# Rescheduling of the Fourier-weight staging DMAs and of the attention-preparation steps inside the gates stage

A Trainium2 kernel in raw Bass, reviewed for correctness before it was run.

## The reference

~~~python
import jax, jax.numpy as jnp
from jax import lax
import numpy as np
import math, functools
D_MODEL = 1024
BATCH = 1
SEQ = 1024
DEPTH = 1
GRID_W = 64
CTX_LEN = 256
N_FOURIER_GROUPS = 4
FOURIER_GROUP_W = 128
FOURIER_W = N_FOURIER_GROUPS * FOURIER_GROUP_W
N_HEADS = 8
QK_NOPE = 64
QK_ROPE = 32
HEAD_QK = QK_NOPE + QK_ROPE
V_DIM = 64
Q_LORA = 256
KV_LORA = 128
MLA_W = N_HEADS * V_DIM
N_BRANCH = 2
D_FF = 4 * D_MODEL
D_IN = FOURIER_W + Q_LORA + KV_LORA + QK_ROPE + N_BRANCH * D_MODEL
ROPE_THETA = 10000.0
Q_BLOCK = 128
EPS = 1e-6
def rmsnorm(x, g):
    xf = x.astype(jnp.float32)
    y = xf * lax.rsqrt(jnp.mean(xf * xf, axis=-1, keepdims=True) + EPS)
    return (y * g.astype(jnp.float32)).astype(x.dtype)
def modulate(h, shift, scale):
    return h * (1 + scale) + shift
def axial_rope_tables(n):
    rows = n // GRID_W
    row = jnp.repeat(jnp.arange(rows, dtype=jnp.float32), GRID_W)
    col = jnp.tile(jnp.arange(GRID_W, dtype=jnp.float32), rows)
    n_freq = QK_ROPE // 4
    freqs = ROPE_THETA ** (-jnp.arange(n_freq, dtype=jnp.float32) / n_freq)
    ang_r = row[:, None] * freqs[None, :]
    ang_c = col[:, None] * freqs[None, :]
    ang = jnp.concatenate([ang_r, ang_r, ang_c, ang_c], axis=-1)
    return jnp.cos(ang), jnp.sin(ang)
def apply_rope(x, cos, sin):
    a1, a2, b1, b2 = jnp.split(x, 4, axis=-1)
    rot = jnp.concatenate([-a2, a1, -b2, b1], axis=-1)
    return x * cos[None, :, None, :].astype(x.dtype) + rot * sin[None, :, None, :].astype(x.dtype)
def split_proj(p):
    o1 = FOURIER_W
    o2 = o1 + Q_LORA
    o3 = o2 + KV_LORA
    o4 = o3 + QK_ROPE
    return p[..., :o1], p[..., o1:o2], p[..., o2:o3], p[..., o3:o4], p[..., o4:]
def fourier_mix(f):
    B, N, _ = f.shape
    fg = f.reshape(B, N, N_FOURIER_GROUPS, FOURIER_GROUP_W).astype(jnp.float32)
    y = jnp.fft.fft2(fg, axes=(1, 3), norm="ortho").real
    return y.reshape(B, N, FOURIER_W).astype(f.dtype)
def mla_kv(kv_lat, k_rope, kv_norm_g, w_kvb, k_gain, rope):
    B, N, _ = kv_lat.shape
    kv = (rmsnorm(kv_lat, kv_norm_g) @ w_kvb).reshape(B, N, N_HEADS, QK_NOPE + V_DIM)
    k_nope, v = kv[..., :QK_NOPE], kv[..., QK_NOPE:]
    k_r = jnp.broadcast_to(k_rope[:, :, None, :], (B, N, N_HEADS, QK_ROPE))
    k = rmsnorm(jnp.concatenate([k_nope, k_r], axis=-1), k_gain)
    if rope is not None:
        k = jnp.concatenate([k[..., :QK_NOPE], apply_rope(k[..., QK_NOPE:], *rope)], axis=-1)
    return k, v
def mla_q(q_lat, q_norm_g, w_qb, q_gain, rope):
    B, N, _ = q_lat.shape
    q = (rmsnorm(q_lat, q_norm_g) @ w_qb).reshape(B, N, N_HEADS, HEAD_QK)
    q = rmsnorm(q, q_gain)
    if rope is not None:
        q = jnp.concatenate([q[..., :QK_NOPE], apply_rope(q[..., QK_NOPE:], *rope)], axis=-1)
    return q
def latent_attention(q, k_all, v_all):
    B, S, H, Dh = q.shape
    nb = S // Q_BLOCK
    qb = q.reshape(B, nb, Q_BLOCK, H, Dh).transpose(1, 0, 2, 3, 4)
    scale = HEAD_QK ** -0.5
    def one_block(qblk):
        s = jnp.einsum('bqhd,bkhd->bhqk', qblk, k_all, preferred_element_type=jnp.float32) * scale
        p = jax.nn.softmax(s, axis=-1).astype(v_all.dtype)
        return jnp.einsum('bhqk,bkhd->bqhd', p, v_all)
    o = lax.map(one_block, qb)
    return o.transpose(1, 0, 2, 3, 4).reshape(B, S, H * V_DIM)
def context_attention(q, k, v):
    B, N = q.shape[0], q.shape[1]
    s = jnp.einsum('bqhd,bkhd->bhqk', q, k, preferred_element_type=jnp.float32) * (HEAD_QK ** -0.5)
    p = jax.nn.softmax(s, axis=-1).astype(v.dtype)
    return jnp.einsum('bhqk,bkhd->bqhd', p, v).reshape(B, N, N_HEADS * V_DIM)
def merge_branches(f_mix, att, gates, w_fourier, w_mla_o, b_gate, w_out):
    g = jax.nn.sigmoid(gates + b_gate)
    g_f, g_a = g[..., :D_MODEL], g[..., D_MODEL:]
    y = g_f * (f_mix @ w_fourier) + g_a * (att @ w_mla_o)
    return y @ w_out
def sq_relu_mlp(h, w_up, w_down):
    return jnp.square(jax.nn.relu(h @ w_up)) @ w_down
def first_inputs(seed: int = 0) -> dict:
    key = jax.random.key(seed)
    ks = jax.random.split(key, 24)
    D, L = D_MODEL, DEPTH
    def w(k, shape, fan_in, mult=1.0):
        return jax.random.normal(k, shape, jnp.float32) * (mult * fan_in ** -0.5)
    def gain(k, shape):
        return 1.0 + 0.05 * jax.random.normal(k, shape, jnp.float32)
    return {
        "x": jax.random.normal(ks[0], (BATCH, SEQ, D), jnp.float32),
        "c": jax.random.normal(ks[1], (BATCH, D), jnp.float32),
        "ctx": jax.random.normal(ks[2], (BATCH, CTX_LEN, D), jnp.float32),
        "c_ctx": jax.random.normal(ks[3], (D,), jnp.float32),
        "ada_w": w(ks[4], (L, D, 6 * D), D, 0.5),
        "ada_b": 0.02 * jax.random.normal(ks[5], (L, 6 * D), jnp.float32),
        "norm1_g": gain(ks[6], (L, D)),
        "norm2_g": gain(ks[7], (L, D)),
        "w_in": w(ks[8], (L, D, D_IN), D),
        "b_gate": 0.02 * jax.random.normal(ks[9], (L, N_BRANCH * D), jnp.float32),
        "w_fourier": w(ks[10], (L, FOURIER_W, D), FOURIER_W),
        "q_norm_g": gain(ks[11], (L, Q_LORA)),
        "w_qb": w(ks[12], (L, Q_LORA, N_HEADS * HEAD_QK), Q_LORA),
        "kv_norm_g": gain(ks[13], (L, KV_LORA)),
        "w_kvb": w(ks[14], (L, KV_LORA, N_HEADS * (QK_NOPE + V_DIM)), KV_LORA),
        "q_gain": gain(ks[15], (L, HEAD_QK)),
        "k_gain": gain(ks[16], (L, HEAD_QK)),
        "w_mla_o": w(ks[17], (L, MLA_W, D), MLA_W),
        "w_out": w(ks[18], (L, D, D), D),
        "w_up": w(ks[19], (L, D, D_FF), D),
        "w_down": w(ks[20], (L, D_FF, D), D_FF),
    }
def first_block(x, c, ctx, c_ctx, ada_w, ada_b, norm1_g, norm2_g, w_in, b_gate, w_fourier, q_norm_g, w_qb,
              kv_norm_g, w_kvb, q_gain, k_gain, w_mla_o, w_out, w_up, w_down):
    rope = axial_rope_tables(x.shape[1])
    for l in range(DEPTH):
        last = l == DEPTH - 1
        mod_x = jax.nn.silu(c) @ ada_w[l] + ada_b[l]
        sh1, sc1, g1, sh2, sc2, g2 = jnp.split(mod_x[:, None, :], 6, axis=-1)
        mod_c = jax.nn.silu(c_ctx) @ ada_w[l] + ada_b[l]
        csh1, csc1, cg1, csh2, csc2, cg2 = jnp.split(mod_c, 6, axis=-1)
        hc = modulate(rmsnorm(ctx, norm1_g[l]), csh1, csc1)
        pc = hc @ w_in[l]
        fc, qlc, kvlc, krc, gc = split_proj(pc)
        kc, vc = mla_kv(kvlc, krc, kv_norm_g[l], w_kvb[l], k_gain[l], None)
        hx = modulate(rmsnorm(x, norm1_g[l]), sh1, sc1)
        px = hx @ w_in[l]
        fx, qlx, kvlx, krx, gx = split_proj(px)
        kx, vx = mla_kv(kvlx, krx, kv_norm_g[l], w_kvb[l], k_gain[l], rope)
        qx = mla_q(qlx, q_norm_g[l], w_qb[l], q_gain[l], rope)
        att_x = latent_attention(qx, jnp.concatenate([kx, kc], axis=1), jnp.concatenate([vx, vc], axis=1))
        y_x = merge_branches(fourier_mix(fx), att_x, gx, w_fourier[l], w_mla_o[l], b_gate[l], w_out[l])
        if not last:
            qc = mla_q(qlc, q_norm_g[l], w_qb[l], q_gain[l], None)
            att_c = context_attention(qc, kc, vc)
            y_c = merge_branches(fourier_mix(fc), att_c, gc, w_fourier[l], w_mla_o[l], b_gate[l], w_out[l])
            ctx = ctx + cg1 * y_c
            hc2 = modulate(rmsnorm(ctx, norm2_g[l]), csh2, csc2)
            ctx = ctx + cg2 * sq_relu_mlp(hc2, w_up[l], w_down[l])
        x = x + g1 * y_x
        h2 = modulate(rmsnorm(x, norm2_g[l]), sh2, sc2)
        x = x + g2 * sq_relu_mlp(h2, w_up[l], w_down[l])
    return x
DEPTH_2 = 2
N_MEM = 256
D_MAIN = D_MODEL
N_POOL_GROUPS = 4
POOL_WINDOWS = (2, 4, 8, 16)
POOL_GROUP = D_MAIN // N_POOL_GROUPS
FOX_HEADS = 16
FOX_HEAD_DIM = D_MAIN // FOX_HEADS
MEM_HEADS = 4
MEM_HEAD_DIM = 128
D_MEM = MEM_HEADS * MEM_HEAD_DIM
D_MIX = D_MAIN + D_MEM
D_IN_2 = 2 * D_MIX
N_A = DEPTH_2 // 2
N_B = DEPTH_2 - N_A
ALPHA = (2 * DEPTH_2) ** 0.25
BETA = (8 * DEPTH_2) ** -0.25
LN_EPS = 1e-5
def layer_norm(x, g, b):
    xf = x.astype(jnp.float32)
    mu = jnp.mean(xf, axis=-1, keepdims=True)
    var = jnp.mean(jnp.square(xf - mu), axis=-1, keepdims=True)
    y = (xf - mu) * lax.rsqrt(var + LN_EPS) * g.astype(jnp.float32) + b.astype(jnp.float32)
    return y.astype(x.dtype)
def causal_multiscale_pool(u, pool_w, pool_scale):
    B, S, _ = u.shape
    ug = u.reshape(B, S, N_POOL_GROUPS, POOL_GROUP)
    cs = jnp.cumsum(ug.astype(jnp.float32), axis=1)
    cs = jnp.pad(cs, ((0, 0), (1, 0), (0, 0), (0, 0)))
    t = jnp.arange(S)
    outs = []
    for gi, w in enumerate(POOL_WINDOWS):
        c = cs[:, :, gi]
        upper = c[:, 1:]
        lower = jnp.concatenate(
            [jnp.zeros((B, w - 1, POOL_GROUP), jnp.float32), c[:, :S + 1 - w]], axis=1)
        count = jnp.minimum(t + 1, w).astype(jnp.float32)[None, :, None]
        outs.append((upper - lower) / count - ug[:, :, gi].astype(jnp.float32))
    pm = jnp.stack(outs, axis=2).astype(u.dtype)
    mixed = jnp.einsum('bsgc,gcd->bsgd', pm, pool_w)
    return mixed.reshape(B, S, D_MAIN) * pool_scale
def shared_kv(x, w_kv_shared, b_forget):
    B, S, _ = x.shape
    h = x @ w_kv_shared
    k = h[..., :D_MAIN].reshape(B, S, FOX_HEADS, FOX_HEAD_DIM)
    v = h[..., D_MAIN:2 * D_MAIN].reshape(B, S, FOX_HEADS, FOX_HEAD_DIM)
    f_logit = h[..., 2 * D_MAIN:].astype(jnp.float32) + b_forget.astype(jnp.float32)
    log_f = jax.nn.log_sigmoid(f_logit)
    cum = jnp.cumsum(log_f, axis=1)
    return k, v, cum
def forgetting_attention(u, k, v, cum):
    B, S, _ = u.shape
    q = u.reshape(B, S, FOX_HEADS, FOX_HEAD_DIM)
    nb = S // Q_BLOCK
    qb = q.reshape(B, nb, Q_BLOCK, FOX_HEADS, FOX_HEAD_DIM).transpose(1, 0, 2, 3, 4)
    cb = cum.reshape(B, nb, Q_BLOCK, FOX_HEADS).transpose(1, 0, 3, 2)
    cum_k = cum.transpose(0, 2, 1)
    starts = jnp.arange(nb) * Q_BLOCK
    kpos = jnp.arange(S)
    scale = FOX_HEAD_DIM ** -0.5
    def block(args):
        qi, ci, s0 = args
        logits = jnp.einsum('bqhd,bkhd->bhqk', qi, k,
                            preferred_element_type=jnp.float32) * scale
        logits = logits + (ci[..., :, None] - cum_k[:, :, None, :])
        qpos = s0 + jnp.arange(Q_BLOCK)
        mask = kpos[None, :] <= qpos[:, None]
        logits = jnp.where(mask[None, None], logits, -jnp.inf)
        p = jax.nn.softmax(logits, axis=-1)
        return jnp.einsum('bhqk,bkhd->bqhd', p.astype(v.dtype), v)
    out = lax.map(block, (qb, cb, starts))
    return out.transpose(1, 0, 2, 3, 4).reshape(B, S, D_MAIN)
def memory_attention(q_mem, mem, w_mem_kv):
    B, S, _ = q_mem.shape
    M = mem.shape[1]
    mkv = mem @ w_mem_kv
    mk = mkv[..., :D_MEM].reshape(B, M, MEM_HEADS, MEM_HEAD_DIM)
    mv = mkv[..., D_MEM:].reshape(B, M, MEM_HEADS, MEM_HEAD_DIM)
    q = q_mem.reshape(B, S, MEM_HEADS, MEM_HEAD_DIM)
    logits = jnp.einsum('bshd,bmhd->bhsm', q, mk,
                        preferred_element_type=jnp.float32) * (MEM_HEAD_DIM ** -0.5)
    p = jax.nn.softmax(logits, axis=-1)
    return jnp.einsum('bhsm,bmhd->bshd', p.astype(mv.dtype), mv).reshape(B, S, D_MEM)
def mixer_sublayer(x, mem, w_in, w_mem_kv, w_out, main_fn):
    h = x @ w_in
    u_main = h[..., :D_MAIN]
    q_mem = h[..., D_MAIN:D_MIX]
    g_main = h[..., D_MIX:D_MIX + D_MAIN]
    g_mem = h[..., D_MIX + D_MAIN:]
    y_main = main_fn(u_main)
    y_mem = memory_attention(q_mem, mem, w_mem_kv)
    y = jnp.concatenate([y_main * jax.nn.silu(g_main), y_mem * jax.nn.silu(g_mem)], axis=-1)
    return y @ w_out
def second_inputs(seed: int = 0) -> dict:
    key = jax.random.key(seed)
    ks = jax.random.split(key, 12)
    x = jax.random.normal(ks[0], (BATCH, SEQ, D_MODEL), jnp.float32)
    mem = jax.random.normal(ks[1], (BATCH, N_MEM, D_MODEL), jnp.float32)
    w_in = jax.random.normal(ks[2], (DEPTH_2, D_MODEL, D_IN_2), jnp.float32) * D_MODEL ** -0.5
    w_mem_kv = jax.random.normal(ks[3], (DEPTH_2, D_MODEL, 2 * D_MEM), jnp.float32) * D_MODEL ** -0.5
    w_out = jax.random.normal(ks[4], (DEPTH_2, D_MIX, D_MODEL), jnp.float32) * (D_MIX ** -0.5 * BETA)
    ln_g = 1.0 + 0.02 * jax.random.normal(ks[5], (DEPTH_2, D_MODEL), jnp.float32)
    ln_b = 0.02 * jax.random.normal(ks[6], (DEPTH_2, D_MODEL), jnp.float32)
    pool_w = jax.random.normal(ks[7], (N_A, N_POOL_GROUPS, POOL_GROUP, POOL_GROUP), jnp.float32) * POOL_GROUP ** -0.5
    pool_scale = 1.0 + 0.1 * jax.random.normal(ks[8], (N_A, D_MAIN), jnp.float32)
    w_kv_shared = jax.random.normal(ks[9], (D_MODEL, 2 * D_MAIN + FOX_HEADS), jnp.float32) * D_MODEL ** -0.5
    b_forget = jax.random.uniform(ks[10], (FOX_HEADS,), jnp.float32, 1.0, 5.0)
    return {"x": x, "mem": mem, "w_in": w_in, "w_mem_kv": w_mem_kv, "w_out": w_out,
            "ln_g": ln_g, "ln_b": ln_b, "pool_w": pool_w, "pool_scale": pool_scale,
            "w_kv_shared": w_kv_shared, "b_forget": b_forget}
def second_block(x, mem, w_in, w_mem_kv, w_out, ln_g, ln_b, pool_w, pool_scale,
              w_kv_shared, b_forget):
    k_sh = v_sh = cum_sh = None
    for layer in range(DEPTH_2):
        if layer < N_A:
            main_fn = functools.partial(causal_multiscale_pool,
                                        pool_w=pool_w[layer], pool_scale=pool_scale[layer])
        else:
            if layer == N_A:
                k_sh, v_sh, cum_sh = shared_kv(x, w_kv_shared, b_forget)
            main_fn = functools.partial(forgetting_attention, k=k_sh, v=v_sh, cum=cum_sh)
        y = mixer_sublayer(x, mem, w_in[layer], w_mem_kv[layer], w_out[layer], main_fn)
        x = layer_norm(ALPHA * x + y, ln_g[layer], ln_b[layer])
    return x
def setup_inputs(seed=0):
    out = dict(first_inputs(seed))
    for name, value in second_inputs(seed + 1).items():
        if name != "x":
            out[name + "_2"] = value
    return out
def reference(
    x, c, ctx, c_ctx, ada_w, ada_b, norm1_g, norm2_g, w_in, b_gate, w_fourier, q_norm_g, w_qb,
    kv_norm_g, w_kvb, q_gain, k_gain, w_mla_o, w_out, w_up, w_down, mem_2, w_in_2, w_mem_kv_2,
    w_out_2, ln_g_2, ln_b_2, pool_w_2, pool_scale_2, w_kv_shared_2, b_forget_2,
):
    x = first_block(
        x, c, ctx, c_ctx, ada_w, ada_b, norm1_g, norm2_g, w_in, b_gate, w_fourier, q_norm_g,
        w_qb, kv_norm_g, w_kvb, q_gain, k_gain, w_mla_o, w_out, w_up, w_down,
    )
    return second_block(
        x, mem_2, w_in_2, w_mem_kv_2, w_out_2, ln_g_2, ln_b_2, pool_w_2, pool_scale_2,
        w_kv_shared_2, b_forget_2,
    )
_drawn_inputs = setup_inputs
def setup_inputs(seed=0):
    import zlib
    import numpy as np
    out = dict(_drawn_inputs(seed))
    spreads = {}
    factors = {'ctx': 8.0,
     'c_ctx': 6.529,
     'norm1_g': 7.826,
     'b_gate': 8.0,
     'q_norm_g': 8.0,
     'w_qb': 3.868,
     'kv_norm_g': 8.0,
     'q_gain': 8.0,
     'k_gain': 8.0,
     'mem_2': 3.037,
     'w_mem_kv_2': 2.868,
     'pool_scale_2': 3.3}
    for name, (base, spread) in spreads.items():
        noise = np.random.default_rng([zlib.crc32(name.encode()), seed]).standard_normal(out[name].shape)
        drawn = base * np.exp(spread * noise) if base else spread * noise
        out[name] = __import__('jax').numpy.asarray(drawn.astype(out[name].dtype))
    for name, factor in factors.items():
        out[name] = (out[name] * factor).astype(out[name].dtype)
    return out
~~~

## The kernel before

This version passed the check below.

Parts that the change does not touch are left out, as marked.

~~~python
import math
from contextlib import ExitStack
import concourse.bass as bass
import numpy as np
from concourse import mybir
ALU = mybir.AluOpType
ACT = mybir.ActivationFunctionType
AXX = mybir.AxisListType.X
F = mybir.dt.float32
R = mybir.dt.float32r
P = 128
T = 1024
CTX = 256
KEYS = T + CTX
D = 1024
KT = D // P
HALF = 512
PW = 1024
NH, NOPE, ROPE, VD = 8, 64, 32, 64
QK = NOPE + ROPE
FW = 512
NG = 4
QL = 256
FF = 4 * D
FOX = 16
MH = 4
MIX = D + MH * P
MT = MIX // P
EPS, LN_EPS = 1e-6, 1e-5
ALPHA = 4 ** 0.25
LEAD = 4
SPLIT_LEAD = 2
COLS = {}
# ... lines 34 to 38 left out
NCOLS = _n
PANELS = (("lat", 4), ("f", 4), ("gates", 20), ("dft", 8), ("merge", 8), ("wout", 24),
          ("mlp", 64), ("pool", 21), ("mem1", 7), ("out1", 12), ("foxv", 4), ("forget", 1), ("foxw", 4), ("fox", 25), ("mem2", 7), ("out2", 12))
P0 = {}
_n = 0
for _name, _w in PANELS:
    P0[_name] = _n
    _n += _w
STREAM_GAP = 25
NP = _n + STREAM_GAP
NPAN = dict(PANELS)
TILES = (("lat", 4), ("gates", 16), ("merge", 16), ("wout", 8), ("mlp", 64), ("pool", 25),
         ("mem1", 7), ("out1", 8), ("mem2", 7), ("out2", 8))
T0 = {}
_n = 0
for _name, _w in TILES:
    T0[_name] = _n
    _n += _w
SHUFFLE = [(i + 8) % 16 + 16 * (i // 16) for i in range(32)]
def kq_panel(h):
    return 0 if h == 0 else 2 + 3 * ((h - 1) // 2) + (0 if h % 2 else 2)
def gate_panel(i):
    return 1 if i == 0 else 3 * i
def half_panel(kind, x):
    return {"kq": kq_panel, "gate": gate_panel, "mq": lambda _: 24}[kind](x)
def projections(h):
    i = h // 2
    if h == FOX - 1:
        return [("mq", 0, 0), ("mq", 0, 1)]
    if h % 2 == 0:
        return [("kq", h + 1, 0), ("kq", h + 1, 1)] + ([("gate", i + 1, 0)] if i < 7 else [])
    return [("gate", i + 1, 1), ("kq", h + 1, 0), ("kq", h + 1, 1)] if i < 7 else []
def first_chunk(qt):
    return qt if qt < 4 else 2 * qt - 4
def chunks_of(qt):
    return 1 if qt < 4 else 2
CHUNKS = 12
PREP = ([("q", i) for i in range(4)] + [("rope", i) for i in range(2)] + [("k", i) for i in range(4)] + [("kctx", 0)] +
        [("v", i) for i in range(5)])
SQUARES = 11
SUMS, ROWS, COLUMNS, STEP0, STEPS = 10, 22, 30, 42, 5
ROWS_MADE, COLUMNS_MADE = (1, 3, 5, 7), (2, 4, 6, 8)
X_PARTS = ((0, 2, "x_loaded"), (2, 5, "x_half"), (5, 8, "wf_moved"))
DFT_AT = 57
WAVES = ("C", "S", "C", "S", "C", "S", "C", "S")
DFT_ORDER = (("P", 0), ("P", 1), ("P", 2), ("P", 3), ("C", 0), ("P", 4), ("P", 5), ("S", 0), ("P", 6), ("P", 7),
             ("C", 1), ("S", 1), ("C", 2), ("S", 2), ("C", 3), ("S", 3))
P_BANK = (4, 5, 6, 7, 0, 1, 0, 1)
HIGH = ("d", "p0", "p1", "p2", "p3", "p4", "p5", "p6", "p7", "w64", "y10", "y11", "row", "e0", "e1", "y20", "y21", "c", "ce0", "ce1") + tuple(f"f{t}" for t in range(8))
LOW = ("d", "m0", "m1", "m2", "p0", "p1", "p2", "ze", "p3", "p4", "p5", "p6", "p7", "w64", "wm", "wp", "y10", "y11", "e", "y20", "y21", "c", "ce") + tuple(f"{x}{t}" for t in range(8) for x in "nsg")
STAGED = 73 * 16
def made_high(name):
    return HIGH.index(name) + 1
def made_low(name):
    return LOW.index(name) + 1
def gate_place(t):
    return t + 2 * (t >= 2) + 2 * (t >= 8)
def gate_panels(t):
    return gate_place(t) + 1 + 2 * (t in (0, 1, 6, 7))
def tiles_by(n):
    return (STEP0 + STEPS * n) // 8
def stored_by(n):
    return sum(16 if PREP[m][0] == "v" else 32 for m in range(n % 2, n + 1, 2))
FILL = (4, 4, 5, 3, 2, 1, 2, 1, 1, 1)
FILL_LAST = (3, 3, 3, 3, 2, 2, 0, 0, 0, 0)
VORDER = (tuple(range(8)), (2, 3, 4, 5, 6, 7, 0, 1))
POOL_TILES = [("u", 0, 0), ("u", 0, 1), ("gate", 0, 0), ("gate", 0, 1)]
for _g in range(1, 4):
    POOL_TILES += [("u", _g, 0), ("u", _g, 1), ("mix", _g - 1, 0), ("mix", _g - 1, 1), ("gate", _g, 0), ("gate", _g, 1)]
POOL_TILES += [("mq", 0, 0), ("mix", 3, 0), ("mix", 3, 1)]
POOL_PANELS = [t for t in POOL_TILES if t[0] != "mix" or t[2] == 0]
def pool_panel(kind, g, t):
    return POOL_PANELS.index((kind, g, 0 if kind == "mix" else t))
MEM_TILES = (("q", 1), ("gate", 0), ("q", 2), ("q", 3), ("gate", 1), ("gate", 2), ("gate", 3))
PAIRS = 16
FIRST = (2, 4)
WOUT = [("w", t) for t in range(3)]
for _t in range(5):
    WOUT += [("m", 2 * _t), ("m", 2 * _t + 1), ("w", _t + 3)]
WOUT += [("m", _m) for _m in range(10, 16)]
def memory_panel(m):
    return ("keys" if m % 8 < 4 else "values", m // 8, m % 4)
def mem_place(kind, h):
    return 4 * (h // 2) + h % 2 + (2 if kind == "gate" else 0)
def mem_tiles_by(l, u):
    return [t for t in range(7) if 3 * (u - 1) + FIRST[l] < 8 * t + 7 <= 3 * u + FIRST[l]]
ORDER = ["lat", "f", "gates", "dft", "mla", "merge", "wout", "mlp", "pool", "mem1", "out1", "forget", "fox", "mem2", "out2"]
def build(nc, d, out, upto=99, dbg=None):
    ctx = ExitStack()
    with ctx:
        def sb(name, shape, dt=F):
            return ctx.enter_context(nc.sbuf_tensor(name, shape, dt))
        raw = [sb(f"raw{i}", [P, PW]) for i in range(2)]
        whi = [sb(f"whi{i}", [P, PW], R) for i in range(2)]
        wlo = [sb(f"wlo{i}", [P, PW], R) for i in range(2)]
        onesf = sb("onesf", [P, P])
        onesr = sb("onesr", [P, P], R)
        ident = sb("ident", [P, P])
        cols = sb("cols", [P, NCOLS])
        modx, modc = sb("modx", [P, 48]), sb("modc", [P, 16])
# ... lines 139 to 161 left out
        ZONE = 160 * 1024
# ... lines 163 to 176 left out
        XT = at("XT", 64, [P, KT, T])
        CT = at("CT", 96, [P, KT, CTX])
# ... lines 179 to 189 left out
        QN, QR = (rsr, at("QN_lo", 156, [P, T], R)), (at("QR_hi", 86, [P, HALF], R), at("QR_lo", 88, [P, HALF], R))
        KV = (rsr, tmpr[1])
# ... lines 192 to 232 left out
        VS = [at(f"VS{n}", 48 * n, [P, 8, KT, P], R) for n in range(2)]
# ... lines 234 to 236 left out
        ET = [[at("ETa_hi", 36, [P, 6, CTX], R), at("ETa_lo", 42, [P, 6, CTX], R)],
              [at("ETb_hi", 80, [P, KT, CTX], R), at("ETb_lo", 88, [P, KT, CTX], R)]]
        other = tmp[0][:, T:KEYS]
        SG = (rs, acc)
        neg_max, row_sum, inv_sum = mx, mxf, stat_pool
        ncum = at("ncum", 88, [P, T])
        Z = at("Z", 96, [P, KT, T])
# ... lines 244 to 247 left out
        ps = ctx.enter_context(nc.psum_tensor("ps", [P, 8 * HALF], F))
        G = [ps[:, 0:1024], ps[:, 1024:2048]]
        def scratch(name, *shape):
            return nc.dram_tensor(name, shape, F, kind="Internal").ap()
# ... lines 252 to 258 left out
        cum_d = scratch("cum_d", FOX, T)
        wb_d, w64_d, wf_d = scratch("wb_d", P, 8, 2 * P), scratch("w64_d", 96, T), scratch("wf_d", 8, P, 4, P)
        v2_d = scratch("v2_d", 2, P, 8, KT, P)
        sems = {}
        def S(name):
            if name not in sems:
                sems[name] = ctx.enter_context(nc.semaphore(name))
# ... lines 266 to 269 left out
        SCALE = {"mem": P ** -0.5}
# ... lines 271 to 296 left out
        PRIMED = {"mk_stored": 1, "mv_stored": 1, "y_lo": 1, "n2_acc": 1, "g_free": 1}
        PV = ps[:, 4 * HALF:6 * HALF]
# ... lines 299 to 304 left out
        SLOTS = 8 * NH
        LAST_QUERIES = (slice(0, 768), slice(768, T))
        def keys_of(g):
            return range(4 * g, min(4 * g + 4, 10))
        def on(stage):
            return ORDER.index(stage) <= upto
        def sp_program(sp):
# ... lines 312 to 328 left out
            def placed(buf, q):
# ... lines 330 to 340 left out
                if q < P0["dft"]:
                    heads = d["w"][g0:g0 + 32:4].rearrange("h p c -> p h c")
                    if q == p0 + 2:
                        return [(buf[:, HALF * k:HALF * k + HALF].rearrange("p (h c) -> p h c", c=NOPE), heads[:, :, QK * k:QK * k + NOPE]) for k in range(2)]
                    if q == p0 + 3:
                        return [(buf[:, QL * k:QL * k + QL].rearrange("p (h c) -> p h c", c=ROPE), heads[:, :, QK * k + NOPE:QK * k + QK]) for k in range(2)]
                    if q == p0 + 10:
                        return [(buf[:, 0:HALF].rearrange("p (h c) -> p h c", c=NOPE), d["w"][g0 + 2:g0 + 34:4].rearrange("h p c -> p h c")[:, :, 0:NOPE])]
                    if q == p0 + 11:
                        return [(buf[:, 0:HALF], d["w"][g0 + 32][:, 0:HALF])]
# ... lines 351 to 395 left out
            ada_chunk(8, 0)
            ada_chunk(9, 1)
            for q in range(2, LEAD):
                sp.wait_ge(S("split"), q - 1)
                sp.dma_start(raw[q % 2][:, :], d["w"][stream(q)]).then_inc(S(f"loaded{q % 2}"), 16)
            c = 10
            for stage in ("lat", "f"):
                if on(stage):
                    for j in range(4):
                        load_panel(stage, 4, 0, j)
                        for _ in range(2):
                            if c < 24:
                                sp.wait_ge(S("ada_used"), c - 9)
                                ada_chunk(c, c % 2)
                                c += 1
            if on("gates"):
                def rope_tables():
                    sp.wait_ge(S("ada_cols"), 9)
                    for r in range(0, P, ROPE):
                        sp.dma_start(cosT[r:r + ROPE, :], d["cos"][NOPE:QK, 0:T]).then_inc(S("rope_loaded"), 16)
                        sp.dma_start(sinT[r:r + ROPE, :], d["sin"][NOPE:QK, 0:T]).then_inc(S("rope_loaded"), 16)
                        sp.dma_start(gains[r:r + ROPE, 2:4], d["cols"][NOPE:QK, COLS["qg"]:COLS["qg"] + 2]).then_inc(S("rope_loaded"), 16)
                    for r in range(0, P, NOPE):
                        sp.dma_start(gains[r:r + NOPE, 0:2], d["cols"][0:NOPE, COLS["qg"]:COLS["qg"] + 2]).then_inc(S("rope_loaded"), 16)
                def store_gate(t):
                    evicted(sp, "gates", 16, 0, t)
                    sp.dma_start(gate_d[t], gst[:, :]).then_inc(S("gate_stored"), 16)
                def store_prep(n):
                    kind, x = PREP[n]
                    j = 1 - n % 2
                    done = S(f"pr_stored{n % 2}")
                    sp.wait_ge(S("pr_lo"), n + 1)
                    if kind == "v":
                        sp.dma_start(v_d[:, :, 2 * x:2 * x + 2, :], f32(vst[j][:, :, :, :])).then_inc(done, 16)
                        return
                    for m in range(2):
                        if kind == "kctx":
                            sp.dma_start(kn_d[m].rearrange("i p c -> p i c")[:, :, T:KEYS], f32(stg[j][m][:, :]).rearrange("p (i c) -> p i c", c=CTX)).then_inc(done, 16)
                        else:
                            sp.dma_start({"q": qn_d, "rope": qr_d, "k": kn_d}[kind][m, x][:, 0:T], f32(stg[j][m][:, :])).then_inc(done, 16)
                fourier = d["w"][16 + STREAM_GAP + P0["merge"]:16 + STREAM_GAP + P0["wout"]]
                def turned_row(u):
                    sp.dma_start(wb_d[u:u + NOPE + 1:NOPE], fourier[:, P - u, 0:HALF].rearrange("t (s x) -> s t x", s=2)).then_inc(S("wf_moved"), 16)
                def zero_rows():
                    sp.dma_start(wb_d[0:NOPE + 1:NOPE].rearrange("s t x -> s (t x)").rearrange("s (a c) -> s a c", a=2),
                                 d["sin"][0:4, 0:T].rearrange("(s a) c -> s a c", a=2)).then_inc(S("wf_moved"), 16)
                    for r in (slice(0, 64), slice(64, 96)):
                        sp.dma_start(w64_d[r], d["sin"][0:r.stop - r.start, 0:T]).then_inc(S("wf_moved"), 16)
                    sp.wait_ge(S("wf_moved"), 64)
                    for r in (0, 32, 64):
                        for b in range(2):
                            sp.dma_start(w64_d[r + 2 * b:r + 2 * b + 2].rearrange("s (t c) -> s t c", c=P),
                                         fourier[:, NOPE, 0:HALF].rearrange("t (s b c) -> b s t c", b=2, c=P)[b]).then_inc(S("wf_moved"), 16)
                for t in range(16):
                    store_gate(t)
                    if t == 0:
                        zero_rows()
                    for u in range(4 * t, 4 * t + 4):
                        if u:
                            turned_row(u)
                    if t == 3:
                        rope_tables()
                    for j in {1: (1, 2, 3), 7: (9, 10, 11)}.get(t, (gate_place(t),)):
                        load_panel("gates", 20, 0, j)
                    if t == 4:
                        sp.wait_ge(S("kr"), 6)
                        for n in range(2):
                            sp.dma_start(kr_d[n], f32(krs[n][NOPE:QK, :])).then_inc(S("kr_stored"), 16)
                    for n in range(len(PREP)):
                        if (STEP0 + STEPS * n - 4) // 8 == t:
                            store_prep(n)
                    if t == 10:
                        sp.wait_ge(S("pr_s"), 6)
                        sp.wait_ge(S("rope_loaded"), 224)
                        sp.dma_start(Draw[:, 0:65], d["w"][DFT_AT + 8][:, 0:65]).then_inc(S("rope_loaded"), 16)
                        sp.dma_start(Draw[:, 65:P], d["w"][DFT_AT + 9][:, 1:64]).then_inc(S("rope_loaded"), 16)
                        sp.dma_start(Draw[:, P:P + 2], d["w"][DFT_AT + 10][:, 0:2]).then_inc(S("rope_loaded"), 16)
                    if t == 13:
                        sp.wait_ge(S("rates"), 9)
                        sp.dma_start(rate_d.rearrange("h (t p) -> (h t) p", p=P), krows[0:NH * 10, :]).then_inc(S("rate_stored"), 16)
            if on("mla"):
                def head_qk(h):
                    a, b = (64 * (h % 2), 64 * (h % 2) + 64), (32 * (h % 4), 32 * (h % 4) + 32)
                    for n in range(2):
                        sp.dma_start(f32(Qa[h % 2][n][0:NOPE, :]), qn_d[n, h // 2, a[0]:a[1], :]).then_inc(S(f"ml_qk{h % 2}"), 16)
                        sp.dma_start(f32(Qa[h % 2][n][NOPE:QK, :]), qr_d[n, h // 4, b[0]:b[1], :]).then_inc(S(f"ml_qk{h % 2}"), 16)
                        sp.dma_start(f32(Ka[h % 2][n][0:NOPE, :]), kn_d[n, h // 2, a[0]:a[1], :]).then_inc(S(f"ml_qk{h % 2}"), 16)
                        if h < 2:
                            sp.dma_start(f32(Ka[h % 2][n][NOPE:QK, :]), kr_d[n]).then_inc(S(f"ml_qk{h % 2}"), 16)
                def head_rates(h):
                    for b, c in zip(keyB[h % 2], (slice(0, T), slice(T, KEYS))):
                        sp.dma_start(b, rate_d[h:h + 1, c].to_broadcast([P, c.stop - c.start])).then_inc(S(f"ml_qk{h % 2}"), 16)
                def head_v(h):
                    sp.dma_start(f32(Va[h % 2][:, :, :]), v_d[:, h]).then_inc(S(f"head_v{h % 2}"), 16)
            if on("dft"):
                for n in (14, 15):
                    sp.wait_ge(S(f"pr_stored{n % 2}"), stored_by(n))
                sp.wait_ge(S("kr_stored"), 32)
                sp.wait_ge(S("rate_stored"), 16)
                sp.wait_ge(S("wf_moved"), STAGED)
                sp.wait_ge(S("panel_done"), P0["dft"])
                for s_ in range(2):
                    sp.dma_start(Wa[NOPE * s_:NOPE * s_ + NOPE, :, :, :].rearrange("p t b c -> p t (b c)"),
                                 fourier[:, 0:NOPE, 256 * s_:256 * s_ + 256].rearrange("t u x -> u t x")).then_inc(S("wf_moved"), 16)
                sp.dma_start(Wb[:, :, :, :].rearrange("p t b c -> p t (b c)"), wb_d).then_inc(S("wf_moved"), 16)
                sp.dma_start(w64, w64_d).then_inc(S("wf_moved"), 16)
                head_qk(0)
                for j in range(4):
                    load_panel("dft", 8, 0, j)
                    if j == 0:
                        head_rates(0)
                sp.wait_ge(S("dft_lo"), made_low("wp"))
                sp.dma_start(wf_d[:, :, 0:2, :].rearrange("t p b c -> p t b c"), Wa[:, :, :, :]).then_inc(S("wf_moved"), 16)
                sp.dma_start(wf_d[:, :, 2:4, :].rearrange("t p b c -> p t b c"), Wm[:, :, :, :]).then_inc(S("wf_moved"), 16)
                sp.wait_ge(S("dft_s"), 8)
                head_v(0)
                head_v(1)
                sp.wait_ge(S("panel_done"), P0["dft"] + 8)
                head_qk(1)
                head_rates(1)
                sp.wait_ge(S("wf_moved"), STAGED + 96)
                for j in range(4, 8):
                    load_panel("dft", 8, 0, j)
# ... lines 519 to 735 left out
        def pe_program(pe):
# ... lines 737 to 744 left out
            def blocks(o, wh, wl, xh, xl, ks, first, last, k0=0, w=T, off=0, ready=None):
                for n, b in enumerate(ks):
# ... lines 747 to 749 left out
                    for h in range(0, w, HALF):
                        e = min(h + HALF, w)
                        st, sp_ = first and n == 0, last and n == len(ks) - 1
                        ins = mm3(o[:, h:e], wh[:, c:c + P], wl[:, c:c + P], xh[:, k0 + n, h:e], xl[:, k0 + n, h:e], st, sp_)
# ... lines 754 to 847 left out
            if on("gates"):
# ... lines 849 to 859 left out
                tiles = gate_tiles()
                def fill(n):
                    for _ in range(n):
                        next(tiles, None)
                def latent_sums():
# ... lines 865 to 875 left out
                    for t in range(KEYS // P):
                        last = nc.tensor.matmul(ps[:, c0 + 18 + t:c0 + 19 + t], tmp[0][NOPE:QK, t * P:t * P + P], onesf[NOPE:QK, 0:1], start=True, stop=True)
                        if t == KEYS // P - 1:
                            last.then_inc(S("norm_sum"), 1)
# ... lines 880 to 888 left out
                def between(sums):
                    n = 0
                    for m, _ in enumerate(sums):
                        if m % 4 == 3:
                            fill(1)
                            n += 1
                    return n
# ... lines 896 to 903 left out
                    if kind == "k" and x == 0:
                        pe.wait_ge(S("kvn_lo"), 1)
                    for c in range(2):
                        o = ps[:, (4 + c) * HALF:(5 + c) * HALF]
                        cs = slice(HALF * c, HALF * c + HALF)
                        if kind in ("q", "rope"):
                            W, per = (QN, HALF) if kind == "q" else (QR, QL)
                            for k in range(2):
                                w = slice(per * k + P * x, per * k + P * x + P)
                                last = mm3(o, W[0][:, w], W[1][:, w], qnhi[:, k, cs], qnlo[:, k, cs], k == 0, k == 1)
                        elif kind == "k":
                            w = slice(P * x, P * x + P)
                            last = mm3(o, KV[0][:, w], KV[1][:, w], kvhi[:, cs], kvlo[:, cs], True, True)
                        elif kind == "kctx":
                            for i in range(2):
                                w = slice(P * (2 * c + i), P * (2 * c + i) + P)
                                last = mm3(o[:, CTX * i:CTX * i + CTX], KV[0][:, w], KV[1][:, w], kvhi[:, T:KEYS], kvlo[:, T:KEYS], True, True)
                        else:
                            w = slice(P * (2 * x + c), P * (2 * x + c) + P)
                            last = mm3(o, kvhi[:, w], kvlo[:, w], KV[0][:, HALF:PW], KV[1][:, HALF:PW], True, True)
                    last.then_inc(S("pr_s"), 1)
                def square_sums(n):
                    kind, x = PREP[n]
                    pe.wait_ge(S("memsets"), 9)
                    pe.wait_ge(S("pr_sq"), n + 1)
                    for t in range(KT):
                        if kind == "rope":
                            c, w, m = 6 * HALF + 64 + 8 * t + 4 * x, 4, sel[:, 2:6]
                        elif kind == "q":
                            c, w, m = 6 * HALF + 8 * t + 2 * x, 2, sel[:, 0:2]
                        elif kind == "k":
                            c, w, m = 7 * HALF + 32 + 8 * t + 2 * x, 2, sel[:, 0:2]
                        else:
                            c, w, m = 7 * HALF + 32 + 8 * (KT + t % 2) + 2 * (t // 2), 2, sel[:, 0:2]
                        last = nc.tensor.matmul(ps[:, c:c + w], acc[:, P * t:P * t + P], m, start=True, stop=True)
                    last.then_inc(S("pr_sums"), 1)
                fill(SUMS)
                n = between(latent_sums())
                fill(ROWS - SUMS - n)
                norm_rows("latkv", rlat, KEYS // P, 4)
                fill(COLUMNS - ROWS)
                n = between(late_columns())
                fill(STEP0 - COLUMNS - n)
                for n in range(len(PREP)):
                    if n == 13:
                        pe.wait_ge(S("rates"), 7)
                        nc.tensor.transpose(ps[0:NH * 10, 6 * HALF:6 * HALF + P], krate[:, :, :].rearrange("p h t -> p (h t)"), ident[:, :]).then_inc(S("rates"), 1)
                    head_tile(n)
                    fill(STEPS)
                    if n < SQUARES:
                        square_sums(n)
                fill(128)
            if on("dft"):
                def channels(t):
                    b = P_BANK[t] * HALF
                    if t == 4:
                        for x in (14, 15):
                            evicted(pe, "gates", 16, 0, x)
                    if t >= 6:
                        pe.wait_ge(S("dft_lo"), made_low(f"p{t - 2}"))
                    for g in range(NG):
                        f = (2 * g + t // 4, slice(P * (t % 4), P * (t % 4) + P))
                        o = ps[:, b:b + HALF].rearrange("p (x b s c) -> p b s x c", x=2, b=2, s=2)[:, g % 2, g // 2]
                        w = [x[:, 0:P].rearrange("p (x c) -> p x c", x=2) for x in (Dhi, Dlo)]
                        last = mm3(o, Fhi[:, f[0], f[1]], Flo[:, f[0], f[1]], w[0], w[1], True, True)
                    last.then_inc(S("dft_s"), 1)
                def wave_panel(n):
                    pe.wait_ge(S("split"), P0["dft"] + n + 1)
                    return dft_weights(n)
                def cosines(n):
                    wh, wl = wave_panel(2 * n)
                    pe.wait_ge(S("dft_lo"), made_low(f"p{max(2 * n + 1, 3)}"))
                    for m in range(3):
                        o = ps[:, (4 + m) * HALF:(5 + m) * HALF] if m < 2 else ps[0:4, 6 * HALF:7 * HALF]
                        c = slice(P * m, P * m + P) if m < 2 else slice(256, FW, 64)
                        for k in range(2):
                            kt = 2 * n + k
                            last = mm3(o, Phi[:, kt, c], Plo[:, kt, c], whi_of(wh, k), whi_of(wl, k), kt == 0, kt == 7)
                    for k in range(2):
                        for x in (Phi, Plo):
                            kt = 2 * n + k
                            last = nc.tensor.matmul(ps[0:1, 7 * HALF:8 * HALF], Dhi[:, P:P + 1], x[:, kt, :], start=kt == 0 and x is Phi, stop=kt == 7 and x is Plo)
                    done(last)
                def sines(n):
                    wh, wl = wave_panel(2 * n + 1)
                    for b in range(2):
                        for k in range(2):
                            kt, c = 2 * n + k, slice(256 + P * b, 256 + P * b + P)
                            last = mm3(ps[:, (2 + b) * HALF:(3 + b) * HALF], Phi[:, kt, c], Plo[:, kt, c], whi_of(wh, k), whi_of(wl, k), kt == 0, kt == 7)
                    done(last)
                pe.wait_ge(S("pr_lo"), len(PREP))
                pe.wait_ge(S("rates"), 9)
                pe.wait_ge(S("dft_hi"), made_high("d"))
                pe.wait_ge(S("dft_lo"), made_low("d"))
                for kind, n in DFT_ORDER:
                    {"P": channels, "C": cosines, "S": sines}[kind](n)
                pe.wait_ge(S("dft_hi"), made_high("row"))
# ... lines 1001 to 1003 left out
            if on("mla"):
# ... lines 1005 to 1035 left out
                def values(u):
# ... lines 1037 to 1039 left out
                    pe.wait_ge(S("ml_lo"), 3 * (2 * u + 2))
                    pe.wait_ge(S("ml_x"), 2 * min(2 * u + 3, SLOTS - 1) + 1)
                    o = ps[:, 4 * HALF + CTX:5 * HALF]
                    for kt in range(10):
# ... lines 1044 to 1240 left out
            def out_proj(l):
                st = f"out{l + 1}"
                have = -1
                for t in range(KT):
# ... lines 1245 to 1251 left out
                    while b < 12 * t + 12:
                        j = b // 8
                        if j != have:
                            wh, wl = panel(st, 12, 0, j)
                            have = j
                        e = min(8 * j + 8, 12 * t + 12)
                        last = blocks(o, wh, wl, Yb[0], Yb[1], range(b - 8 * j, e - 8 * j), b == 12 * t, e == 12 * t + 12, k0=b - 12 * t,
                                      ready=(lambda k: pe.wait_ge(S("yb_lo"), MT * l + k + 1)) if t == 0 else None)
# ... lines 1260 to 1308 left out
            if on("fox"):
# ... lines 1310 to 1337 left out
                def scores(h, qt):
# ... lines 1339 to 1344 left out
                    for x in range(chunks_of(qt)):
# ... lines 1346 to 1351 left out
                        if h and c == 1:
                            pe.wait_ge(S("fx_inv"), 3 * h)
                        c0, c1 = HALF * x, min(HALF * x + HALF, (qt + 1) * P)
                        b = (c % 3) * HALF
                        q = Q1[j][:, qt * P:qt * P + P]
# ... lines 1357 to 1362 left out
                def flips(h, qt):
                    pe.wait_ge(S("fx_e"), 8 * h + qt + 1)
                    for x in range(chunks_of(qt)):
# ... lines 1366 to 1368 left out
                        b = (3 + n % 2) * HALF
                        for kt in range(4 * x, min(4 * x + 4, qt + 1)):
                            last = nc.tensor.transpose(ps[:, b + P * (kt - 4 * x):b + P * (kt - 4 * x) + P], tmp[qt % 2][:, P * kt:P * kt + P], ident[:, :])
                        last.then_inc(S("fx_t"), 1)
                def values(h, p):
                    n = 2 * p + 1
                    E = ET[p % 2]
# ... lines 1376 to 1399 left out
                for h in range(FOX):
                    steps = half_tiles(h)
                    share = FILL if h < FOX - 2 else FILL_LAST
                    def fill(n):
                        for _ in range(n):
                            next(steps, None)
                    for qt in range(8):
                        scores(h, qt)
                        if qt:
                            flips(h, qt - 1)
                        fill(share[qt])
                        if qt in (3, 5, 7):
                            values(h, qt // 2 - 1)
                    fill(share[8])
                    if h == FOX - 1:
                        next(ahead)
                    flips(h, 7)
                    inverse_rows(h)
                    fill(share[9])
                    if h == FOX - 1:
                        for _ in range(2):
# ... lines 1421 to 1428 left out
        NORM = {"n1": 0, "n1c": 1, "latkv": 2, "n2": 3, "ln0": 4, "ln1": 5}
        APPLY = {"n1": 0, "n1c": 8, "n2": 16, "ln0": 24, "ln1": 32}
# ... lines 1431 to 1465 left out
        def act_program(act):
# ... lines 1467 to 1514 left out
            if on("f"):
# ... lines 1516 to 1530 left out
                copy(tmp[1][:, :], kvl[:, :], S("lat_sq"), ACT.Square)
                copy(tmp[0][NOPE:QK, :], kr[NOPE:QK, :], S("lat_sq"), ACT.Square)
            if on("gates"):
                def gate(t):
# ... lines 1535 to 1573 left out
                copy(rlat, rlat, S("norm_root"), ACT.Sqrt)
                copy(kr[NOPE:QK, :], kr[NOPE:QK, :], S("kr"), scale=cols[NOPE:QK, COLS["kg"]:COLS["kg"] + 1])
                gate(2)
                gate(3)
# ... lines 1578 to 1582 left out
                act.wait_ge(S("kr"), 4)
                copy(krs[0][NOPE:QK, :], kr[NOPE:QK, :], S("kr"))
                act.wait_ge(S("rope_loaded"), 224)
                for n in range(len(PREP)):
# ... lines 1587 to 1601 left out
            if on("dft"):
                for t in range(KT):
                    act.wait_ge(S("dft_s"), t + 1)
                    copy(Phi[:, t, :], ps[:, P_BANK[t] * HALF:(P_BANK[t] + 1) * HALF], S("dft_hi"))
                act.wait_ge(S("wf_moved"), STAGED + 64)
                copy(W64[0:96, :], w64, S("dft_hi"))
                panels_done(act, "dft", 8, 0, 6)
# ... lines 1609 to 1621 left out
            if on("mla"):
                act.wait_ge(S("wf_moved"), STAGED + 96)
                act.wait_ge(S("consts"), 32)
                copy(identr[:, :], ident[:, :], S("identr"))
# ... lines 1626 to 1804 left out
            def out_proj(l):
# ... lines 1806 to 1810 left out
                for k in range(KT):
# ... lines 1812 to 1815 left out
                    if k >= 2:
                        act.wait_ge(S("ln_acc"), 14 * l + 2 * max(k - 2, 1))
                    copy(tmp[k % 2][:, 0:T], Z[:, k, :], S("ln_sq"), ACT.Square)
                copy(stat[:, 11:12], ln_eps, S("aside"), ACT.Sqrt)
# ... lines 1820 to 1857 left out
            if on("fox"):
# ... lines 1859 to 1888 left out
                def flip_hi(h, qt):
# ... lines 1890 to 1892 left out
                    for x in range(chunks_of(qt)):
                        n = CHUNKS * h + first_chunk(qt) + x
                        k0, k1 = 4 * x, min(4 * x + 4, qt + 1)
                        act.wait_ge(S("fx_t"), n + 1)
                        b = (3 + n % 2) * HALF
# ... lines 1898 to 1925 left out
        def dve_program(dve):
# ... lines 1927 to 1994 left out
            if on("f"):
# ... lines 1996 to 2033 left out
                nc.vector.scalar_tensor_tensor(kvlo[:, :], kvl[:, :], col("kvng"), f32(kvhi[:, :]), ALU.mult, ALU.subtract).then_inc(S("kvn_lo"), 1)
                r = slice(NOPE, QK)
                dve.wait_ge(S("kr"), 1)
                dve.wait_ge(S("rope_loaded"), 224)
# ... lines 2038 to 2046 left out
            if on("gates"):
# ... lines 2048 to 2086 left out
                def channel_constants():
# ... lines 2088 to 2090 left out
                    dve.wait_ge(S("dft_lo"), made_low("m0"))
                    for r in (0, NOPE):
                        nc.vector.memset(keep[r:r + 1, :], 0.0).then_inc(S("dft_lo"), 1)
                for n in range(len(PREP)):
# ... lines 2095 to 2099 left out
            if on("dft"):
# ... lines 2101 to 2108 left out
                flat = lambda x: x[:, :, :, :].rearrange("p t b c -> p (t b c)")
                dve.wait_ge(S("wf_moved"), STAGED + 64)
                nc.vector.scalar_tensor_tensor(flat(Wm), flat(Wa), keep, flat(Wb), ALU.mult, ALU.subtract).then_inc(S("dft_lo"), 1)
                dve.wait_ge(S("dft_lo"), made_low("wm"))
# ... lines 2113 to 2124 left out
            if on("mla"):
                def row_max(t):
# ... lines 2127 to 2134 left out
                    for n, (c0, c1, o) in enumerate(((T, KEYS, 4), (0, T, 2 * (t % 2)))):
                        if n:
                            dve.wait_ge(S("ml_x"), 2 * t + 1)
                        nc.vector.tensor_tensor_reduce(tmp[t % 2][:, c0:c1], ps[:, o * HALF:o * HALF + c1 - c0], keyB[h % 2][1 - n], qrate[:, qt, h:h + 1],
                                                       top if n else -3e38, ALU.mult, ALU.max, top).then_inc(S("ml_x"), 1)
                    dve.wait_ge(S("ml_x"), 2 * t + 2)
                    nc.vector.tensor_scalar(col_, top, -1.0, None, ALU.mult).then_inc(S("ml_max"), 1)
# ... lines 2142 to 2481 left out
            if on("forget"):
# ... lines 2483 to 2495 left out
                dve.wait_ge(S("fg"), 3)
                nc.vector.tensor_scalar(tmp[0][r, 0:T], tmp[0][r, 0:T], 0.0, None, ALU.min).then_inc(S("gate_log"), 1)
                dve.wait_ge(S("gate_log"), 2)
                tt(acc[r, 0:T], tmp[1][r, 0:T], tmp[0][r, 0:T], ALU.subtract, S("gate_log"))
# ... lines 2500 to 2502 left out
            if on("fox"):
# ... lines 2504 to 2521 left out
                def row_max(h, qt, x):
# ... lines 2523 to 2529 left out
                    if x:
                        dve.wait_ge(S("fx_x"), n)
                    c0, c1 = HALF * x, min(HALF * x + HALF, (qt + 1) * P)
                    b = (n % 3) * HALF
                    nc.vector.tensor_tensor_reduce(tmp[qt % 2][:, c0:c1], ps[:, b:b + c1 - c0], ncB[:, c0:c1], -1.0, col_ if x else 3e38, ALU.add,
                                                   ALU.min, col_).then_inc(S("fx_x"), 1)
                def flip_lo(h, qt, x):
                    p = qt // 2
                    n = CHUNKS * h + first_chunk(qt) + x
                    k0, k1 = 4 * x, min(4 * x + 4, qt + 1)
                    dve.wait_ge(S("fx_hi"), n + 1)
                    b = (3 + n % 2) * HALF
# ... lines 2542 to 2613 left out
def _stream(i):
# ... lines 2615 to 2620 left out
    for h in range(NH):
        q = qb[:, QK * h:QK * h + QK].reshape(2, P, QK).transpose(1, 0, 2).reshape(1, P, 2 * QK)
        parts += [_padded(q), gates[2 * h:2 * h + 1], _padded(kvb[None, :, P * h:P * h + P]), gates[2 * h + 1:2 * h + 2]]
    parts.append(_padded(kvb.reshape(P, NH, P)[:, :, NOPE:].reshape(1, P, FW)))
    ang = 2 * np.pi * (np.outer(np.arange(T), np.arange(T)) % T) / T
    cos, sin = np.cos(ang).astype(np.float32), np.sin(ang).astype(np.float32)
# ... lines 2627 to 2660 left out
def _rope():
# ... lines 2662 to 2666 left out
    cos, sin = np.ones((QK, KEYS), np.float32), np.zeros((QK, KEYS), np.float32)
    cos[NOPE:, :T] = np.cos(ang)
    sign = np.array([-1.0] * 8 + [1.0] * 8 + [-1.0] * 8 + [1.0] * 8, np.float32)[:, None]
    sin[NOPE:, :T] = np.sin(ang) * sign
    return cos, sin
def kernel(**inputs):
# ... lines 2673 to 2675 left out
    cos, sin = _rope()
    few = np.array([[1.0 / min(t + 1, 2 << g) for t in range(16)] for g in range(4)], np.float32)
    arrays = {
        "w": _stream(i),
# ... lines 2680 to 2691 left out
    d = {n: nc.dram_tensor(f"in_{n}", a.shape, F, kind="ExternalInput").ap() for n, a in arrays.items()}
    out = nc.dram_tensor("out", (KT, P, T), F, kind="ExternalOutput").ap()
# ... lines 2694 to 2697 left out
~~~

## The change

The change spreads the DRAM-to-DRAM copies that build `wb_d` and `w64_d` more evenly over the sixteen gate tiles. Zero fills go out at tile 1, turned rows in batches of about five from tile 2, and the middle rows in three portions at tiles 3 to 5. It also adds `step_of(n)`, which gives the tensor engine two extra gate steps after preparation 4 and two more after preparation 5. The store slots on the SP queue follow the same function, so early gate tiles are less crowded by DMA traffic and the later preparations wait less.

~~~diff
--- before.py
+++ after.py
@@ -86,8 +86,11 @@
 P_BANK = (4, 5, 6, 7, 0, 1, 0, 1)
 HIGH = ("d", "p0", "p1", "p2", "p3", "p4", "p5", "p6", "p7", "w64", "y10", "y11", "row", "e0", "e1", "y20", "y21", "c", "ce0", "ce1") + tuple(f"f{t}" for t in range(8))
 LOW = ("d", "m0", "m1", "m2", "p0", "p1", "p2", "ze", "p3", "p4", "p5", "p6", "p7", "w64", "wm", "wp", "y10", "y11", "e", "y20", "y21", "c", "ce") + tuple(f"{x}{t}" for t in range(8) for x in "nsg")
 STAGED = 73 * 16
+ZEROED = 4 * 16
+def step_of(n):
+    return STEP0 + STEPS * n + 2 * (n > 4) + 2 * (n > 5)
 def made_high(name):
     return HIGH.index(name) + 1
 def made_low(name):
     return LOW.index(name) + 1
@@ -440,20 +443,16 @@
                     sp.dma_start(wb_d[0:NOPE + 1:NOPE].rearrange("s t x -> s (t x)").rearrange("s (a c) -> s a c", a=2),
                                  d["sin"][0:4, 0:T].rearrange("(s a) c -> s a c", a=2)).then_inc(S("wf_moved"), 16)
                     for r in (slice(0, 64), slice(64, 96)):
                         sp.dma_start(w64_d[r], d["sin"][0:r.stop - r.start, 0:T]).then_inc(S("wf_moved"), 16)
-                    sp.wait_ge(S("wf_moved"), 64)
-                    for r in (0, 32, 64):
-                        for b in range(2):
-                            sp.dma_start(w64_d[r + 2 * b:r + 2 * b + 2].rearrange("s (t c) -> s t c", c=P),
-                                         fourier[:, NOPE, 0:HALF].rearrange("t (s b c) -> b s t c", b=2, c=P)[b]).then_inc(S("wf_moved"), 16)
+                def middle_rows(r):
+                    if r == 0:
+                        sp.wait_ge(S("wf_moved"), ZEROED)
+                    for b in range(2):
+                        sp.dma_start(w64_d[r + 2 * b:r + 2 * b + 2].rearrange("s (t c) -> s t c", c=P),
+                                     fourier[:, NOPE, 0:HALF].rearrange("t (s b c) -> b s t c", b=2, c=P)[b]).then_inc(S("wf_moved"), 16)
                 for t in range(16):
                     store_gate(t)
-                    if t == 0:
-                        zero_rows()
-                    for u in range(4 * t, 4 * t + 4):
-                        if u:
-                            turned_row(u)
                     if t == 3:
                         rope_tables()
                     for j in {1: (1, 2, 3), 7: (9, 10, 11)}.get(t, (gate_place(t),)):
                         load_panel("gates", 20, 0, j)
@@ -461,10 +460,16 @@
                         sp.wait_ge(S("kr"), 6)
                         for n in range(2):
                             sp.dma_start(kr_d[n], f32(krs[n][NOPE:QK, :])).then_inc(S("kr_stored"), 16)
                     for n in range(len(PREP)):
-                        if (STEP0 + STEPS * n - 4) // 8 == t:
+                        if (step_of(n) - 4) // 8 == t:
                             store_prep(n)
+                    if t == 1:
+                        zero_rows()
+                    if 3 <= t < 6:
+                        middle_rows(32 * (t - 3))
+                    for u in range(max(1, 5 * t - 10), min(NOPE, 5 * t - 5)):
+                        turned_row(u)
                     if t == 10:
                         sp.wait_ge(S("pr_s"), 6)
                         sp.wait_ge(S("rope_loaded"), 224)
                         sp.dma_start(Draw[:, 0:65], d["w"][DFT_AT + 8][:, 0:65]).then_inc(S("rope_loaded"), 16)
@@ -948,9 +953,9 @@
                     if n == 13:
                         pe.wait_ge(S("rates"), 7)
                         nc.tensor.transpose(ps[0:NH * 10, 6 * HALF:6 * HALF + P], krate[:, :, :].rearrange("p h t -> p (h t)"), ident[:, :]).then_inc(S("rates"), 1)
                     head_tile(n)
-                    fill(STEPS)
+                    fill(step_of(n + 1) - step_of(n))
                     if n < SQUARES:
                         square_sums(n)
                 fill(128)
             if on("dft"):
~~~

## The check

The check is the build for the chip, then a run in the instruction-level simulator with its race detector on. The run must end, and the outputs must be finite and agree with the reference within bounds. The ways it can end:

A. it passes
B. a data race: two accesses to the same memory (SBUF, PSUM or DRAM) that nothing orders, a PSUM bank conflict among them
C. a semaphore race: a wait that different increments can meet, or an increment or clear that is not ordered with a wait and can change what the wait sees
D. deadlock or hang: instructions wait on each other for ever, whether the build finds the cycle, the simulator stops, or the run times out
E. NaN or inf turns up in an output or on the way
F. wrong values: finite, but they differ from the reference by more than the check allows
G. a read of memory that was never written or still holds another tile's data, or an access out of bounds
H. the build refuses the kernel: no space, an operand or instruction that the hardware rules do not allow, or a check of the builder such as low-precision accumulation
I. the chip stops the program with an error

## The review, before the run

**Semaphore `wf_moved`, the highest risk.** The total still adds up. One increment comes from the third X part, `(5, 8, "wf_moved")`, three from `zero_rows`, six from `middle_rows` and 63 from `turned_row`. That is 73 DMAs, and `STAGED = 73 * 16`. The later waits for `STAGED`, `STAGED + 64` and `STAGED + 96` each need every increment issued up to that point, so they stay exact.

The intermediate wait is different. Before the change, `sp.wait_ge(S("wf_moved"), 64)` stood directly after the three zero DMAs. Only four DMAs had then been issued on the semaphore, so 64 meant that all four had landed.

The new loop, trip by trip:
- t=1: `zero_rows()` issues three DMAs. `range(max(1, -5), min(64, 0))` is empty. The issued total is 4 × 16 = 64.
- t=2: `range(max(1, 0), min(64, 5))` is 1, 2, 3, 4. Four `turned_row` DMAs go out, and the issued total is 128.
- t=3: `middle_rows(0)` runs `sp.wait_ge(S("wf_moved"), ZEROED)`, with `ZEROED = 64`.

The wait asks for 64 of a possible 128. The X part (16) plus three turned rows (48) also adds up to it. The Trainium skill's page "DMA: Bandwidth & Descriptors" says that DMAs sharing a semaphore can fill each other's count, and that one queue does not order completions.

Nothing else visible closes the gap. SP waits on gate evictions, `ada_cols` and panel splits between t=1 and t=3. No other shown wait on `wf_moved` falls in this interval.

**What the wait protects.** `w64_d[r]` is zero-filled over rows 0–63 and 64–95. `middle_rows` then overwrites rows r to r+3 at r = 0, 32 and 64. This is write-after-write in DRAM, and the weakened wait is placed to order it. Portions 32 and 64 depend on the same wait. In simulated time the zero fills probably finish long before t=3, so the values would likely be right. The ordering fault remains, and the semaphore wait comes before the first conflicting DMA.

The kernel avoids partial counts elsewhere: three X parts use three semaphores, `pr_stored{n % 2}` is split by parity, and SP waits `rope_loaded` 224 before adding to it.

**Turned rows.** They cover u = 1 to 63 exactly once; t=14 gives 60–63 and t=15 is empty. They write `wb_d[u]` and `wb_d[u+64]`, apart from zero rows 0 and 64. Safe.

**PE steps.** `step_of` gives 62, 69, 76, 81 for n = 4 to 7 and 121 for n = 15, with `fill(128)` as a remainder. The generator yields the same tiles. Safe.

**Deadlock through `tiles_by`.** It was not updated. If gates below `tiles_by(n)` are evicted before preparation n, the two-bank rotation holds. At step 81 tile 10 needs gate 8 gone, and `tiles_by(6)` is 9. The store of n=11 moves to t=12, and gate 12 precedes preparation 13 because `tiles_by(13)` is 13. The loop body is not shown, so a small doubt remains, but it would bite later than t=3.

**Store slots.** n = 13 goes to t=13 and n = 14 and 15 to t=14. All sixteen are stored once, so `stored_by` still matches. SP's waits at t=10 and t=13 are still satisfiable.

**Shapes, dtypes, numerics, space.** The DMA patterns are unchanged, no operand moves, and no arithmetic changes. Every staged byte is still written before `STAGED`.

**Least trusted place:** the `ZEROED` wait in `middle_rows`, with turned rows already issued at t=2. A sound form would wait before the first turned row or give the zero fills their own semaphore.

Chances: A 9%, B 14%, C 69%, D 4%, E 0.5%, F 1.5%, G 1%, H 0.5%, I 0.5%.

Forecast: C.

## The result

The version failed with a semaphore race.

~~~text
SemaphoreRace: SP (I-311) waits for semaphore $107 wf_moved >= 64, which can be met by SP (I-280) (incremented it to 32), SP (I-281) (incremented it to 48), SP (I-282) (incremented it to 64) and also by SP (I-288) (incremented it to 96), SP (I-289) (incremented it to 112), SP (I-290) (incremented it to 128): on hardware the wait may pass after either.
~~~

## The repair

A later version passed the same check. Against the failing version:

~~~diff
--- before.py
+++ after.py
@@ -93,19 +93,19 @@
 def made_high(name):
     return HIGH.index(name) + 1
 def made_low(name):
     return LOW.index(name) + 1
 def gate_place(t):
     return t + 2 * (t >= 2) + 2 * (t >= 8)
 def gate_panels(t):
     return gate_place(t) + 1 + 2 * (t in (0, 1, 6, 7))
 def tiles_by(n):
-    return (STEP0 + STEPS * n) // 8
+    return step_of(n) // 8
 def stored_by(n):
     return sum(16 if PREP[m][0] == "v" else 32 for m in range(n % 2, n + 1, 2))
 FILL = (4, 4, 5, 3, 2, 1, 2, 1, 1, 1)
 FILL_LAST = (3, 3, 3, 3, 2, 2, 0, 0, 0, 0)
 VORDER = (tuple(range(8)), (2, 3, 4, 5, 6, 7, 0, 1))
 POOL_TILES = [("u", 0, 0), ("u", 0, 1), ("gate", 0, 0), ("gate", 0, 1)]
 for _g in range(1, 4):
     POOL_TILES += [("u", _g, 0), ("u", _g, 1), ("mix", _g - 1, 0), ("mix", _g - 1, 1), ("gate", _g, 0), ("gate", _g, 1)]
 POOL_TILES += [("mq", 0, 0), ("mix", 3, 0), ("mix", 3, 1)]
@@ -459,20 +459,20 @@
                     if t == 4:
                         sp.wait_ge(S("kr"), 6)
                         for n in range(2):
                             sp.dma_start(kr_d[n], f32(krs[n][NOPE:QK, :])).then_inc(S("kr_stored"), 16)
                     for n in range(len(PREP)):
                         if (step_of(n) - 4) // 8 == t:
                             store_prep(n)
                     if t == 1:
                         zero_rows()
-                    if 3 <= t < 6:
-                        middle_rows(32 * (t - 3))
+                    if 2 <= t < 5:
+                        middle_rows(32 * (t - 2))
                     for u in range(max(1, 5 * t - 10), min(NOPE, 5 * t - 5)):
                         turned_row(u)
                     if t == 10:
                         sp.wait_ge(S("pr_s"), 6)
                         sp.wait_ge(S("rope_loaded"), 224)
                         sp.dma_start(Draw[:, 0:65], d["w"][DFT_AT + 8][:, 0:65]).then_inc(S("rope_loaded"), 16)
                         sp.dma_start(Draw[:, 65:P], d["w"][DFT_AT + 9][:, 1:64]).then_inc(S("rope_loaded"), 16)
                         sp.dma_start(Draw[:, P:P + 2], d["w"][DFT_AT + 10][:, 0:2]).then_inc(S("rope_loaded"), 16)
                     if t == 13:
~~~

## Which parts matter

Each of these was run through the same check:

- only the part of the repair at lines 102 to 102 (from `return (STEP0 + STEPS * n) // 8`) of the failing version: failed with a semaphore race, as before
- only the part of the repair at lines 468 to 469 (from `if 3 <= t < 6:`) of the failing version: passed the check

## Why

The fault is the place of one wait relative to the DMAs that share its semaphore. `middle_rows` begins with `sp.wait_ge(S("wf_moved"), ZEROED)` when `r == 0`, and `ZEROED = 4 * 16` is 64. The wait stands for four DMAs: the X part that `X_PARTS` puts on `wf_moved`, and the three zero fills in `zero_rows`. The number means "all four have landed" only while no other DMA on `wf_moved` that is unordered with them has been issued.

Before the change this held, because the wait followed the three zero fills directly inside `zero_rows`. The change put the wait two trips after the zero fills and let other increments in between:

- Trip t=1: `if t == 1: zero_rows()` issues three DMAs. The semaphore goes from 16 to 32, 48 and 64. These are I-280, I-281 and I-282 of the message. The turned-row loop is empty, since its upper bound `min(NOPE, 5 * t - 5)` is 0.
- Trip t=2: the range is `max(1, 0)` to `min(64, 5)`. So `turned_row` runs for u = 1, 2, 3 and 4, and the issued total goes to 80, 96, 112 and 128. I-288, I-289 and I-290 of the message are the last three of these.
- Trip t=3: `if 3 <= t < 6: middle_rows(32 * (t - 3))` reaches the wait for 64. This is I-311.

At the wait 128 has been issued and 64 is asked for. Nothing orders the completion of a zero fill before that of a turned row. For example, the X part and three turned rows also add up to 64. That is what the message says: the wait can be met by the zero fills and also by the turned rows.

The message does not list the turned row that brings the count to 80. The evidence does not settle why, and the explanation does not need it.

The wait guards a real conflict. `zero_rows` writes `w64_d` rows 0 to 95. `middle_rows` then writes rows r to r+3 for r = 0, 32 and 64.

The part of the repair that counts is `if 2 <= t < 5: middle_rows(32 * (t - 2))`. In trip t=2 the call stands before the turned-row loop, and that loop is empty at t=1. When SP reaches the wait, exactly 64 has been issued on `wf_moved`, so 64 again means all four DMAs. The first turned row is issued only after it. The portions r = 32 and r = 64 go out at t=3 and t=4, after SP has passed that wait. The repair therefore makes the wait exact again. This part alone passed.

The other part, `return step_of(n) // 8` in `tiles_by`, has nothing to do with this fault. Alone it failed with the same semaphore race. Since the other part passed without it, the old `tiles_by` formula did not make the check fail either.

The total of 73 DMAs behind `STAGED` is the same in all three versions, so the later waits were never the problem. Giving the zero fills their own semaphore, with the wait moved to it and `STAGED` lowered by their three DMAs, should also remove the race; that is not run. The evidence does not show whether the simulated run would have given wrong values had the checker not stopped it.

## On a chip

The wait alone can be met by other DMAs' counts, so it does not by itself keep late zeros of `w64_d` from overwriting the middle rows. The skill page "DMA: Bandwidth & Descriptors" states that DMAs in flight on one semaphore can fill each other's count and that one queue does not order their writes. Whether the gate and panel work of two trips between the zero fills and the wait orders them is not shown by any run.

## The review in hindsight

The review forecast C and named the wait that the tool reported. The deciding step was the trip-by-trip count: 64 issued at t=1, "the issued total is 128" at t=2, then "The wait asks for 64 of a possible 128." The tool's numbers match it.

It also chose rightly between B and C. It argued that "the semaphore wait comes before the first conflicting DMA", and the checker did stop at the wait.

Its check of `STAGED = 73 * 16` kept the blame off the later waits. One of its two proposed repairs, to "wait before the first turned row", is what the passing version does.

The doubt it left on `tiles_by` under deadlock was kept small, and the runs close it: the version with the old formula and only the moved call passed.

## What to carry to other kernels

When a change moves a wait, or moves DMAs across it, recount what has been issued on that semaphore at the moment the wait is reached. If a wait on a shared DMA semaphore asks for less than everything issued so far, other completions can meet it unless something else orders them after the DMAs it stands for. A final total that still adds up says nothing about the waits in the middle. Check whether another DMA on the same semaphore, from any queue, can be issued before such a wait has passed.
